# A change to a kernel

A Trainium2 kernel in raw Bass. Each change is traced through the code before it is run; then its result is given, and at the end why.

## The inputs

From the reference program:

~~~python
D_MODEL = 1024
BATCH = 1
SEQ = 256
DEPTH = 2
N_MIXERS = 2
N_LAYERS_A = (DEPTH + 1) // 2
N_LAYERS_B = DEPTH // 2
A_HEADS = 4
A_QK_DIM = D_MODEL // (2 * A_HEADS)
A_V_DIM = D_MODEL // A_HEADS
A_CHUNK = 128
A_HQ = A_HEADS * A_QK_DIM
A_HV = A_HEADS * A_V_DIM
A_IN_COLS = 2 * A_HQ + 2 * A_HV + 2 * A_HEADS
B_HEADS = 8
B_HEAD_DIM = D_MODEL // (2 * B_HEADS)
B_V_DIM = 2 * B_HEAD_DIM
B_ROT_DIM = B_HEAD_DIM // 4
ROPE_THETA = 500000.0
Q_BLOCK = 128
B_IN_COLS = 3 * D_MODEL
N_EXPERTS = 16
N_GROUPS = 4
EXPERTS_PER_GROUP = N_EXPERTS // N_GROUPS
TOP_K = 2
D_EXPERT = 512
MOE_BLOCK = 128
EPS = 1e-6
RW_HEADS = 8
RW_HEAD = 64
RW_DIM = RW_HEADS * RW_HEAD
RW_LORA_W = 64
RW_LORA_A = 64
RW_LORA_G = 128
RW_SPLITS = [RW_DIM, 2 * RW_DIM, 3 * RW_DIM, 3 * RW_DIM + RW_LORA_W,
             3 * RW_DIM + RW_LORA_W + RW_LORA_A]
SG_GROUPS = 4
SG_CHUNK = 128
SG_GROUP_DIM = 128
SG_DIM = SG_GROUPS * SG_GROUP_DIM
AB_IN_DIM = AB_SHIFT_DIM + 2 * SG_DIM
MLA_HEADS = 16
def setup_inputs(seed=0):
    out = dict(first_inputs(seed))
    for name, value in second_inputs(seed + 1).items():
        if name != "x":
            out[name + "_2"] = value
    return out
def setup_inputs(seed=0):
    import zlib
    import numpy as np
    out = dict(_drawn_inputs(seed))
    spreads = {}
    factors = {'a_h_norm': 3.146,
     'b_q_norm': 5.425,
     'b_k_norm': 7.773,
     'b_lam_k1': 2.699,
     'b_lam_k2': 3.351,
     'b_o_norm': 3.678,
     'rw_w2_2': 8.0,
     'rw_a0_2': 2.877,
     'rw_k_k_2': 8.0,
     'rw_k_a_2': 4.887,
     'rw_gn_g_2': 8.0,
     'rw_gn_b_2': 7.707,
     'sg_ln_g_2': 8.0,
     'sg_ln_b_2': 8.0,
     'sg_b_2': 2.749,
     'mla_q_norm_2': 8.0,
     'mla_kv_norm_2': 8.0,
     'moe_b_group_2': 8.0,
     'moe_b_expert_2': 8.0}
    for name, (base, spread) in spreads.items():
        noise = np.random.default_rng([zlib.crc32(name.encode()), seed]).standard_normal(out[name].shape)
        drawn = base * np.exp(spread * noise) if base else spread * noise
        out[name] = jnp.asarray(drawn.astype(out[name].dtype))
    for name, factor in factors.items():
        out[name] = (out[name] * factor).astype(out[name].dtype)
    return out
~~~

## The kernel

This version passes the check below. Parts that the changes do not touch are left out, as marked.

~~~python
from contextlib import ExitStack, contextmanager
import math
import numpy as np
import concourse.bass as bass
from concourse import mybir
F32 = mybir.dt.float32
I32 = mybir.dt.int32
ALU = mybir.AluOpType
ACT = mybir.ActivationFunctionType
AX_X = mybir.AxisListType.X
P = 128
D = 1024
KT = D // P
S = 256
TT = S // P
# ... lines 16 to 27 left out
RC = 32
# ... lines 29 to 76 left out
    names, at, parts = {}, 0, []
# ... lines 78 to 108 left out
def stage(nc, tag, names):
    names = names.split()
    with ExitStack() as held:
        sems = [held.enter_context(nc.semaphore(f"{tag}_{n}", num=STAGE_SEM0 + i)) for i, n in enumerate(names)]
        with nc.Block() as block:
            yield (block, *sems)
        nc.all_engine_barrier(sems_to_clear=range(STAGE_SEM0, STAGE_SEM0 + len(names)))
def linker(eng, sem):
    count = [0]
    def link(ins):
        count[0] += 1
        ins.then_inc(sem, 1)
        eng.wait_ge(sem, count[0])
    return link
def marker(eng, sem):
    count = [0]
    def mark(ins):
        count[0] += 1
        ins.then_inc(sem, 1)
        return count[0]
    def need(mark_no):
        eng.wait_ge(sem, mark_no)
    return mark, need
# ... lines 132 to 136 left out
        def sb(name, shape, dt=F32):
# ... lines 138 to 141 left out
        self.big = sb("scratch", [P, NBUF * BUF])
        self.B = [self.big[:, i * BUF:(i + 1) * BUF] for i in range(NBUF)]
        self.PS = ctx.enter_context(nc.psum_tensor("PS", [P, 8, BANK], F32))
# ... lines 145 to 149 left out
        self.act_rows = sb("act_rows", [P, 512])
        self.ada_win = sb("ada_windows", [P, KT, 63])
        self.ada_ones = sb("ada_ones", [P, 63])
        self.ident = sb("ident", [P, P])
        self.ones = sb("ones", [P, P])
        self.ones64 = sb("ones64", [P, P])
# ... lines 156 to 162 left out
        at, _ = VCOL[name]
        return self.vec[:, at + j:at + j + w]
    def const(self, name):
        at, w = self.cnames[name]
        return self.consts[:, at:at + w]
    def row(self, name, j=0, w=None):
        at, ww = RCOL[name]
# ... lines 170 to 172 left out
        _, a, b = self.plan[u].shape
# ... lines 174 to 190 left out
    out, at = [], 0
# ... lines 192 to 197 left out
def project(C, tag, tiles, units, evict, on="act", nb=4, loads=(), late={}, late_evict=None,
            vector=None, vector_end=None, scalar_at={}, tensor_at={}):
# ... lines 200 to 202 left out
    for i, (u, _, _, _) in enumerate(tiles):
# ... lines 204 to 208 left out
        def _(sp):
            for dst, src in loads:
                sp.dma_start(dst, src).then_inc(landed, 16)
            C.refill(sp, u0, units)
            if loads:
                sp.wait_ge(landed, 16 * len(loads))
# ... lines 215 to 248 left out
            def _(act):
                evictions(act)
        else:
            @block.vector
            def _(dve):
                evictions(dve)
        if late or vector:
            @block.vector
            def _(dve):
                link = linker(dve, chain)
                if vector:
                    vector(dve, link, evicted, aside, reply, landed)
                for i in sorted(late):
                    dve.wait_ge(summed, i + 1)
                    late_evict(link, i, C.PS[0:tiles[i][2], i % nb, 0:tiles[i][3]]).then_inc(late_evicted, 1)
                if vector_end:
                    vector_end(dve, link, evicted)
    C.used += units
def cm_tiles(C, u, x, cols=None, m=P, kt=KT, at=0):
# ... lines 268 to 271 left out
def tm_tiles(C, u, x, kt=KT, cols=slice(None)):
# ... lines 273 to 275 left out
def norm(C, tag, src, groups, per, mat, n, eps, sq, out, post=None, affine=None, center=None, floor=None,
         setup=None, loads=(), before=None):
    nc = C.nc
    v = lambda x: x if len(x.shape) == 3 else x.rearrange("p (j t) -> p j t", t=S)
    src, sq = v(src), v(sq)
# ... lines 281 to 292 left out
            def _(sp):
                for dst, s in loads:
                    sp.dma_start(dst, s).then_inc(landed, 16)
                sp.wait_ge(landed, 16 * len(loads))
# ... lines 297 to 375 left out
def modulated_norm(C, tag, gain, shift, scale, loads=(), before=None):
# ... lines 377 to 384 left out
def layer_norm(C, tag, src, g, b, loads=(), before=None):
# ... lines 386 to 392 left out
        def _(act):
            nc.scalar.activation(C.small[:, 8:16], C.v("c", 0, 8), ACT.Silu).then_inc(silu, 1)
        @block.vector
        def _(dve):
            nc.vector.memset(C.ada_ones[:, :], 0.0).then_inc(cleared, 1)
            nc.vector.memset(C.ada_win[:, :, :], 0.0).then_inc(cleared, 1)
            dve.wait_ge(silu, 1)
            dve.wait_ge(cleared, 2)
            nc.vector.memset(C.ada_ones[:, 31:32], 1.0)
            nc.vector.tensor_copy(C.ada_win[:, :, 31:32], C.small[:, 8:16].unsqueeze(2))
def ada_unit(C, pe, at, u, last_u=23):
# ... lines 404 to 415 left out
        last = C.nc.vector.tensor_scalar(acc, w[:, k, :], c, None, ALU.mult) if k == 0 else \
# ... lines 417 to 420 left out
def ada_finish(C, tag, units=0, first=0, n=24):
    nc = C.nc
    u0 = C.used
    rows = C.B[8][:, 512:1024]
# ... lines 425 to 427 left out
            def _(sp):
                C.refill(sp, u0, units)
        @block.scalar
        def _(act):
            act.wait_ge(summed, 1)
            nc.scalar.copy(rows, C.PS[:, ADA_BANK, :]).then_inc(taken, 1)
        @block.tensor
        def _(pe):
            for u in range(units):
                ada_unit(C, pe, u0 + u, first + u, first + units - 1)
            nc.tensor.transpose(C.PS[:, 0, 0:P], C.ident[:, :], C.ident[:, :]).then_inc(summed, 1)
            pe.wait_ge(taken, 1)
            for j in range(4):
                last = nc.tensor.transpose(C.PS[:, 1, j * P:(j + 1) * P], rows[:, j * P:(j + 1) * P], C.ident[:, :])
            last.then_inc(turned, 1)
        @block.vector
        def _(dve):
            link = linker(dve, chain)
            dve.wait_ge(turned, 1)
            got = C.PS[:, 1, :].rearrange("p (j g u) -> p u j g", g=4, u=32)[:, first:first + n]
            m = C.mod[:, 4 * first:4 * (first + n)]
            link(nc.vector.tensor_reduce(m.rearrange("p (u j) -> p u j", j=4), got, AX_X, ALU.add))
            nc.vector.tensor_tensor(m, m, C.v("b_ada", 4 * first, 4 * n), ALU.add)
# ... lines 451 to 459 left out
def attention(C, tag, items, scale, causal, maps, scores, values, combine, buf, mask):
# ... lines 461 to 464 left out
    E = [buf[:, i * W:(i + 1) * W].rearrange("p (m k) -> p m k", m=maps) for i in range(4)]
    at = 4 * W
# ... lines 467 to 473 left out
    bank = lambda i, w0, w1: C.PS[:, first[i % ahead]:first[i % ahead] + maps, w0:w1]
    with stage(nc, tag, "chain scored limit expd probs transposed probs_T pv_done out") as (
# ... lines 476 to 511 left out
        def _(dve):
            mark, need = marker(dve, chain)
            for i in range(n + 2):
                j = i - 2
                if i < n:
                    nk = nks[i]
                    dve.wait_ge(scored, i + 1)
                    if causal:
                        diag = bank(i, (nk - 1) * P, nk * P)
                        masked = mark(nc.vector.tensor_tensor(diag, diag, mask.unsqueeze(1).to_broadcast([P, maps, P]), ALU.add))
# ... lines 522 to 597 left out
    at = [i for i, x in enumerate(ML_UNITS) if x == "w"]
# ... lines 599 to 615 left out
        for n, at in enumerate(fold_at):
# ... lines 617 to 650 left out
        def _(act):
            act.wait_ge(abs_z, 1)
            nc.scalar.activation(tmp, tmp, ACT.Exp, scale=-1.0).then_inc(log1p, 1)
            act.wait_ge(log1p, 1)
            nc.scalar.activation(tmp, tmp, ACT.Ln, bias=1.0).then_inc(log1p, 1)
            act.wait_ge(u_ready, 2)
            nc.scalar.activation(emt, emt, ACT.Exp)
        @block.sync
        def _(sp):
            C.refill(sp, a0, 2)
        @block.tensor
        def _(pe):
            for x in range(2):
                ada_unit(C, pe, a0 + x, 12 + x)
            pe.wait_ge(u_ready, 1)
            for tt in range(TT):
                last = nc.tensor.transpose(C.PS[:, 0, 4 * tt:4 * tt + 4], u[:, tt * P:(tt + 1) * P], C.ident[0:4, 0:4])
            last.then_inc(u_T, 1)
# ... lines 669 to 675 left out
        def _(sp):
            C.refill(sp, a0 + 2, 10)
# ... lines 678 to 735 left out
        def _(act):
            for h in range(4):
                act.wait_ge(clamped, h + 1)
                nc.scalar.activation(Dm[h % 2], Dm[h % 2], ACT.Exp).then_inc(expd, 1)
# ... lines 740 to 755 left out
def diff_attention(C):
# ... lines 757 to 761 left out
    rot, mask, inv = m[:, 0:P], m[:, P:2 * P], m[:, 256:257]
# ... lines 763 to 777 left out
    half = float(np.nextafter(np.float32(math.pi), np.float32(0)))
# ... lines 779 to 808 left out
    with ExitStack() as held:
        squared, square_sum, logged, root, normed, scaled, turned, roped = (
# ... lines 811 to 880 left out
def mla(C):
# ... lines 882 to 890 left out
    rot, mask = m[:, 0:P], m[:, P:2 * P]
# ... lines 892 to 961 left out
def cross_attention(C, tag, src, gain, bias):
# ... lines 963 to 978 left out
    means, squares = C.PS[:, 4, 0:S], C.PS[:, 5, 0:S]
    with ExitStack() as held:
        mean_sum, centered, squared, square_sum, logged, root, scaled, normed = (
# ... lines 982 to 1069 left out
def route(C, tag, M, X, hier):
    nc = C.nc
    E, G = M.E, 4
# ... lines 1073 to 1080 left out
        at = o[0]
# ... lines 1082 to 1084 left out
    tmp, h1, h2, mk, sel, gs = take(E), take(E), take(E), take(E), take(E), take(E)
    pair = take(24)
# ... lines 1087 to 1091 left out
    with stage(nc, tag, "chain logits sig chosen ranks ex") as (block, chain, logits, sig, chosen, ranks, ex):
# ... lines 1093 to 1127 left out
        def _(dve):
# ... lines 1129 to 1144 left out
            gt = gs[:, :, 0:G]
# ... lines 1146 to 1195 left out
    live, before, key, hit, one = (o1(i) for i in range(5))
# ... lines 1197 to 1214 left out
def build_pick(nc, M, e, done):
    for tt in range(TT):
        for x in range(2):
            col = bass.ds(e + x, 1)
# ... lines 1219 to 1230 left out
        last = nc.tensor.transpose(C.PS[0:w, 3, tt * P:(tt + 1) * P], M.pick_w[:, tt, 0:w], C.ident[:, :])
# ... lines 1232 to 1237 left out
def row_product(C, x, ws, bank, col=slice(None), ks=None):
# ... lines 1239 to 1253 left out
        last = nc.tensor.transpose(C.PS[:, bank, f * P:f * P + w], M.act[0:w, f * P:(f + 1) * P], C.ident[0:w, 0:w])
# ... lines 1255 to 1259 left out
        last = nc.tensor.matmul(C.PS[:, bank, j * S:(j + 1) * S], M.yg[0:w, d * P:(d + 1) * P], gT[0:w, :],
                                start=True, stop=True)
# ... lines 1262 to 1266 left out
def experts(C, tag, M, sources, halves):
# ... lines 1268 to 1272 left out
    with stage(nc, tag, names) as (block, picked, gathered, taken, first_done, gate_done, up_done, silu_done, act_ready, act_turned,
                                   actT_ready, down_done, y_taken, scattered, added, gT_moved, chain):
        @block.sync
        def _(sp):
            with sp.Fori(0, pairs - 1) as i:
                for j in range(6):
                    v = u0 + RING + j
                    src = sources[j // 2](2 * i + (2 + j % 2))
                    sp.wait_ge(C.slot_free[v % RING], i + v // RING)
                    sp.dma_start(C.unit(v), src).then_inc(C.slot_loaded[v % RING], 16)
            C.refill(sp, u0 + 6 * (pairs - 1), 6)
# ... lines 1284 to 1325 left out
        def _(act):
            act.wait_ge(gathered, 1)
            take_gathered(C, M, P, taken)
            with act.Fori(0, pairs) as p:
# ... lines 1330 to 1341 left out
                for half in range(2):
                    act.wait_ge(down_done, 2 * p + (half + 1))
                    if half:
                        for j in range(4, 6):
                            act.sem_inc(C.freed(u0 + j), 1)
                    nc.scalar.copy(M.yg[:, half * 512:(half + 1) * 512], C.PS[:, 5 + half, :]).then_inc(y_taken, 1)
        @block.vector
        def _(dve):
            build_pick(nc, M, 0, picked)
            nc.vector.memset(M.gT, 0.0).then_inc(y_taken, 1)
            nc.vector.memset(M.yg, 0.0).then_inc(y_taken, 1)
            nc.vector.memset(M.yacc, 0.0).then_inc(added, 1)
            list_left(C, M, linker(dve, chain))
            with dve.Fori(0, pairs) as p:
# ... lines 1356 to 1359 left out
                for j in range(2, 4):
                    dve.sem_inc(C.freed(u0 + j), 1)
# ... lines 1362 to 1370 left out
def experts_left(C, tag, M, loads, gate, up):
    nc = C.nc
    names = "gate_in up_in down_in picked gathered taken gate_done silu_done act_ready act_turned actT_ready down_done y_taken scattered added"
    with stage(nc, tag, names) as (block, gate_in, up_in, down_in, picked, gathered, taken, gate_done, silu_done, act_ready, act_turned,
# ... lines 1375 to 1383 left out
        def _(sp):
            def body(n):
                e = entry(sp, 1, n, M.E - 1)
                parts = [(dst, src(e)) for dst, src in loads]
                sp.wait_ge(down_done, n + 1)
                for (dst, src), loaded in zip(parts, (gate_in, up_in, down_in)):
                    sp.dma_start(dst, src).then_inc(loaded, 16)
            blocks(sp, body)
        @block.tensor
        def _(pe):
            pe.sem_inc(down_done, 1)
            def body(n):
# ... lines 1396 to 1398 left out
                pe.wait_ge(taken, n + 1)
# ... lines 1400 to 1408 left out
                row_product(C, M.actT, [M.ow_down], 6, slice(512, 1024)).then_inc(down_done, 1)
                pe.wait_ge(y_taken, n + 1)
# ... lines 1411 to 1415 left out
        def _(act):
            def body(n):
# ... lines 1418 to 1425 left out
                nc.scalar.copy(M.yg[0:64, :], C.PS[0:64, 5:7, :].rearrange("p b n -> p (b n)")).then_inc(y_taken, 1)
            blocks(act, body)
        @block.vector
        def _(dve):
            dve.sem_inc(added, 1)
            def body(n):
                e, first = entry(dve, 1, n, M.E - 1), entry(dve, 9, n, S - 64)
                for tt in range(TT):
                    col = bass.ds(e, 1)
# ... lines 1435 to 1452 left out
def moe1(C, tag, l):
# ... lines 1454 to 1457 left out
    src = (lambda e: gu[e, :, 0:4, :], lambda e: gu[e, :, 4:8, :], lambda e: dn[e])
# ... lines 1459 to 1466 left out
def moe2(C, tag, l):
# ... lines 1468 to 1471 left out
    src = (lambda e: g[e], lambda e: u[e], lambda e: d[e])
# ... lines 1473 to 1479 left out
def mixer_ab_loads(C):
    t = C.t
    W, w2, g2 = C.B[3], C.B[9][:, 0:512], C.B[9][:, 512:1024]
    Hf = C.H[:, :, :].rearrange("p j t -> p (j t)")
# ... lines 1484 to 1489 left out
def mixer_ab(C, close):
    nc = C.nc
    B = C.B
    half = lambda b, i: tiles3(b, 4 * i, 4)
# ... lines 1494 to 1570 left out
    A, G = half(B[3], 0), half(B[3], 1)
# ... lines 1572 to 1581 left out
    KK, BV = half(B[5], 0), half(B[5], 1)
    K2, E = half(B[6], 0), half(B[6], 1)
    At, Bt, Kt, Rt = half(B[7], 0), half(B[7], 1), half(B[8], 0), half(B[8], 1)
    RN = half(B[8], 1)
    BON = A
    flat = lambda x: x.rearrange("p j t -> p (j t)")
    PC = C.small[:, 32:64].rearrange("p (j c) -> p j c", j=4)
    def decays(dve, link, evicted, aside, reply, landed):
# ... lines 1590 to 1592 left out
        link(nc.vector.memset(flat(E).rearrange("p (n c) -> p n c", c=RC)[:, :, 0:1], 0.0))
        dve.wait_ge(evicted, 4)
        link(nc.vector.tensor_scalar(LW, LW, -math.exp(-0.5), None, ALU.mult))
        link(nc.vector.tensor_tensor_scan(flat(CS), flat(E), flat(LW), 0.0, ALU.mult, ALU.add))
        nc.vector.tensor_tensor(LW, CS, LW, ALU.subtract)
        dve.wait_ge(evicted, 8)
        for j in range(4):
            last = nc.vector.tensor_scalar(K2[:, j, :], A[:, j, :], 1.0, C.v("rw_k_a_2", j), ALU.subtract, ALU.mult)
        link(last)
        link(nc.vector.scalar_tensor_tensor(K2, K2, 1.0, k, ALU.add, ALU.mult))
        for j in range(4):
            nc.vector.scalar_tensor_tensor(E[:, j, :], r[:, j, :], C.v("rw_r_k_2", j), K2[:, j, :], ALU.mult, ALU.mult)
    project(C, "rw_lora", tiles, 0, evict, vector=decays)
    def post(link, b):
        w = slice(2 * b, 2 * b + 2)
# ... lines 1608 to 1613 stand in the diff
        @block.tensor
        def _(pe):
            for j in range(4):
# ... lines 1617 to 1623 stand in the diff
                    for j in range(4):
                        last = nc.tensor.transpose(C.PS[:, 2 + 2 * n + tt, j * P:(j + 1) * P],
                                                   src[:, j, tt * P:(tt + 1) * P], C.ident[:, :])
                last.then_inc(turned, 1)
        @block.scalar
        def _(act):
            nc.scalar.activation(Bt, CS, ACT.Exp, scale=-1.0).then_inc(expd, 1)
            nc.scalar.activation(Rt, CS, ACT.Exp).then_inc(expd, 1)
            nc.scalar.activation(At, LW, ACT.Exp).then_inc(expd, 1)
            act.wait_ge(expd, 3)
            for n, dst in enumerate((Vtok, Btok, Ktok)):
                act.wait_ge(turned, n + 1)
                nc.scalar.copy(dst, C.PS[:, 2 + 2 * n:4 + 2 * n, :])
        @block.vector
        def _(dve):
# ... lines 1639 to 1650 stand in the diff
    OT, NT = m8(B[1][:, 0:1024]), m8(B[1][:, 1024:2048])
    X0 = m8(B[9][:, 0:1024])
# ... lines 1653 to 1839 stand in the diff
        link(last)
    def post(link, b):
        w = slice(2 * b, 2 * b + 2)
        for j in range(2 * b, 2 * b + 2):
            last = nc.vector.scalar_tensor_tensor(YI[:, j, :], YI[:, j, :], C.v("rw_gn_g_2", j), RN[:, j, :], ALU.mult, ALU.mult)
        link(last)
        link(nc.vector.tensor_tensor(YI[:, w, :], YI[:, w, :], BON[:, w, :], ALU.add))
        nc.vector.tensor_tensor(MIX[:, w, :], YI[:, w, :], G[:, w, :], ALU.mult)
    norm(C, "rw_gn", YT, 4, 1, C.ones64[:, :], 64, GN_EPS_COL, B[7][:, 0:1024], RN, post, center=YI, setup=setup)
    T = tiles3(B[0])
    project(C, "ab_out", cm_tiles(C, 0, MIX) + cm_tiles(C, 1, MIX), 2, add_alpha(C, T), on="dve",
            loads=cross_attention_loads(C))
    return T
def weight_plan(t):
# ... lines 1854 to 1878 left out
def two_blocks(nc, t, cnames, out):
    with ExitStack() as ctx:
        C = Chip(nc, t, ctx, cnames)
        C.plan = weight_plan(t)
        with stage(nc, "start", "landed") as (block, landed):
            @block.sync
            def _(sp):
                small = [(C.vec[:, :], t["vec"]), (C.ident[:, :], C.const("ident")), (C.ones[:, :], C.const("ones")),
                         (C.ones64[:, :], C.const("ones64")), (C.X[:, :, :], t["x_T"])] + mlstm_loads(C)
                for dst, src in small:
                    sp.dma_start(dst, src).then_inc(landed, 16)
                for v in range(RING):
                    C.load(sp, v)
                sp.wait_ge(landed, 16 * len(small))
            @block.vector
            def _(dve):
                for col, value in ((EPS_COL, EPS), (LN_EPS_COL, LN_EPS), (GN_EPS_COL, GN_EPS), (ONE_COL, 1.0)):
                    nc.vector.memset(C.small[:, col:col + 1], value)
# ... lines 1897 to 1916 left out
            def _(sp):
                sp.dma_start(out, C.X[:, :, :]).then_inc(stored, 16)
                sp.wait_ge(stored, 16)
def column(a):
    return np.ascontiguousarray(np.asarray(a, np.float32).reshape(-1, P).T)
def lay_out(x):
# ... lines 1923 to 1934 left out
    rows = []
# ... lines 1936 to 1971 left out
~~~

## The check

Each version is built for the chip and then run in the instruction-level simulator with its race detector on. The run must end, and the outputs must be finite and agree with the reference within bounds. A version can fail by a data race, a semaphore race, a deadlock, NaN or inf, wrong values, a read of memory that it has not written, or a refusal by the build. The simulator fills memory that was never written with NaN and refuses most reads of bytes that still belong to an earlier tile. The race detector takes semaphore waits and drains, with what follows from them, as order. Queue order serves between TensorE's matmuls and transposes, except in the row-tile case below; on another engine it does not order a compute instruction's write after an earlier compute instruction's read, whatever the distance. It also counts as data races, when nothing orders them, two engines on one PSUM bank and 32-partition quadrant, reads included; two matmuls from different row tiles of one tiling mode into one bank and quadrant; and two Pool instructions in which different Q7 cores both read or both write the same 16 partitions, the cores being counted from each operand's start partition. A wait on an engine's compute instruction covers its earlier compute instructions. Most reads of SBUF or PSUM bytes last written under another tensor's name are refused, padding included.

## Change 1, to the kernel above

~~~diff
--- before.py
+++ after.py
@@ -1608,6 +1608,9 @@
         link(nc.vector.tensor_tensor(KK[:, w, :], KK[:, w, :], RN[:, w, :], ALU.mult))
         nc.vector.tensor_tensor(BV[:, w, :], KK[:, w, :], A[:, w, :], ALU.mult)
     norm(C, "rw_kkn", KK, 4, 1, C.ones64[:, :], 1, None, At, RN, post, floor=1e-12)
+    Bs, Ks = BV, K2
+    by_chunk = lambda x: x.rearrange("p j (c u) -> p j c u", u=RC)
+    to_end = PC.unsqueeze(3).to_broadcast([P, 4, S // RC, RC])
     Btok, Ktok = (B[4][:, i * 1024:(i + 1) * 1024].rearrange("p (t c) -> p t c", t=TT) for i in range(2))
     Htok, Vtok = (B[2][:, i * 1024:(i + 1) * 1024].rearrange("p (t c) -> p t c", t=TT) for i in range(2))
     with stage(nc, "rw_scale", "chain expd bonus made turned") as (block, chain, expd, bonus, made, turned):
@@ -1617,7 +1620,7 @@
                 last = nc.tensor.matmul(C.PS[:, j // 2, (j % 2) * S:(j % 2 + 1) * S], C.ones64[:, :], E[:, j, :],
                                         start=True, stop=True)
             last.then_inc(bonus, 1)
-            for n, src in enumerate((v, Bt, Kt)):
+            for n, src in enumerate((v, Bs, Ks)):
                 if n:
                     pe.wait_ge(made, n)
                 for tt in range(TT):
@@ -1639,12 +1642,15 @@
             link = linker(dve, chain)
             dve.wait_ge(expd, 1)
             link(nc.vector.tensor_tensor(Kt, K2, Bt, ALU.mult))
-            nc.vector.tensor_tensor(Bt, BV, Bt, ALU.mult).then_inc(made, 2)
+            link(nc.vector.tensor_tensor(Bt, BV, Bt, ALU.mult))
+            dve.wait_ge(expd, 2)
+            link(nc.vector.tensor_copy(PC, by_chunk(Rt)[:, :, :, RC - 1]))
+            nc.vector.tensor_tensor(by_chunk(Bs), by_chunk(Bt), to_end, ALU.mult).then_inc(made, 1)
+            nc.vector.tensor_tensor(by_chunk(Ks), by_chunk(Kt), to_end, ALU.mult).then_inc(made, 1)
             dve.wait_ge(bonus, 1)
             nc.vector.tensor_tensor(BON, C.PS[:, 0:2, :].rearrange("p b (h t) -> p (b h) t", t=S), v, ALU.mult)
+            nc.vector.tensor_tensor(Rt, r, Rt, ALU.mult)
             dve.wait_ge(expd, 3)
-            link(nc.vector.tensor_copy(PC, flat(Rt).rearrange("p (j c u) -> p j c u", j=4, u=RC)[:, :, :, RC - 1]))
-            nc.vector.tensor_tensor(Rt, r, Rt, ALU.mult)
             nc.vector.scalar_tensor_tensor(At, At, -1.0, KK, ALU.mult, ALU.mult)
     m8 = lambda x: x.rearrange("p (h c) -> p h c", c=P)
     UM, UT = m8(B[0][:, 0:1024]), m8(B[0][:, 1024:2048])
@@ -1653,187 +1659,276 @@
     Hf = C.H[:, :, :].rearrange("p j t -> p (j t)")
     WT = m8(Hf[:, 0:1024])
     masks = [Hf[:, 1024 + i * P:1024 + (i + 1) * P] for i in range(5)]
-    m_d, m_dT, m_oT, m_ltT, m_leT = (x.unsqueeze(1).to_broadcast([P, 8, P]) for x in masks)
-    ident8 = C.ident[:, :].unsqueeze(1).to_broadcast([P, 8, P])
+    m_d, m_dT, m_oT, m_ltT, m_leT = (x.unsqueeze(1).to_broadcast([P, 4, P]) for x in masks)
+    ident4 = C.ident[:, :].unsqueeze(1).to_broadcast([P, 4, P])
     MB, MK = (b.rearrange("p (t h c) -> p t h c", t=TT, h=8) for b in (B[5], B[6]))
-    GT = At
+    Gtok = [C.act_rows[:, :], B[9][:, 0:512]]
     Y, Zs = UM, UT
-    def bank8(b):
-        return C.PS[:, b:b + 2, :].rearrange("p b (h c) -> p (b h) c", c=P)
-    for tb in range(TT):
-        tc = slice(tb * P, (tb + 1) * P)
-        rows = [(slice(64 * (i // 4), 64 * (i // 4) + 64), i % 4) for i in range(8)]
-        hcol = [slice(P * (i % 4) + 64 * (i // 4), P * (i % 4) + 64 * (i // 4) + 64) for i in range(8)]
-        def products(pe, bank, lhs, rhs):
-            for i, (rw, pair) in enumerate(rows):
-                last = nc.tensor.matmul(bank8(bank)[:, i, :], lhs[rw, pair, tc], rhs[rw, pair, tc], start=True, stop=True)
-            return last
-        def each(bank, lhs, rhs):
-            for i in range(8):
-                last = nc.tensor.matmul(bank8(bank)[:, i, 0:rhs.shape[2]], lhs[:, i, :], rhs[:, i, :], start=True, stop=True)
-            return last
-        with stage(nc, f"rw_mat{tb}", "chain product masked turned") as (block, chain, product, masked, turned):
-            @block.tensor
-            def _(pe):
-                products(pe, 0, Bt, At).then_inc(product, 1)
-                products(pe, 2, At, Bt).then_inc(product, 1)
-                products(pe, 4, Kt, At).then_inc(product, 1)
-                products(pe, 6, Bt, Rt).then_inc(product, 1)
-                pe.wait_ge(masked, 1)
-                products(pe, 0, Kt, Rt).then_inc(product, 1)
-                pe.wait_ge(masked, 2)
-                for j in range(4):
-                    last = nc.tensor.transpose(C.PS[:, 2, j * P:(j + 1) * P], At[:, j, tc], C.ident[:, :])
-                last.then_inc(turned, 1)
-                pe.wait_ge(masked, 3)
-                for i in range(8):
-                    last = nc.tensor.matmul(C.PS[:, 4, i * 64:(i + 1) * 64], NT[:, i, :], Vtok[:, tb, hcol[i]], start=True, stop=True)
-                last.then_inc(turned, 1)
-            @block.vector
-            def _(dve):
-                link = linker(dve, chain)
-                dve.wait_ge(product, 1)
-                link(nc.vector.tensor_tensor(UT, bank8(0), m_dT, ALU.mult))
-                link(nc.vector.tensor_tensor(OT, bank8(0), m_oT, ALU.mult))
-                dve.sem_inc(masked, 1)
-                dve.wait_ge(product, 2)
-                link(nc.vector.tensor_tensor(UM, bank8(2), m_d, ALU.mult))
-                dve.sem_inc(masked, 1)
-                dve.wait_ge(product, 3)
-                link(nc.vector.tensor_tensor(NT, bank8(4), m_ltT, ALU.mult))
-                dve.sem_inc(masked, 1)
-                link(nc.vector.tensor_tensor(WT, UT, ident8, ALU.add))
-                dve.wait_ge(product, 5)
-                link(nc.vector.tensor_tensor(MB[:, tb, :, :], bank8(6), m_leT, ALU.mult))
-                link(nc.vector.tensor_tensor(MK[:, tb, :, :], bank8(0), m_leT, ALU.mult))
-            @block.scalar
-            def _(act):
-                act.wait_ge(turned, 1)
-                for hh in range(2):
-                    nc.scalar.copy(X0[:, 4 * hh:4 * hh + 4, 0:64],
-                                   C.PS[:, 2, :].rearrange("p (j c) -> p j c", c=P)[:, :, 64 * hh:64 * hh + 64])
-                act.wait_ge(turned, 2)
-                nc.scalar.copy(X0[:, :, 64:128], C.PS[:, 4, :].rearrange("p (i c) -> p i c", c=64))
-        with stage(nc, f"rw_inv{tb}", "chain squared grown taken taken_T applied solved gturned") as (
-                block, chain, squared, grown, taken, taken_T, applied, solved, gturned):
-            @block.tensor
-            def _(pe):
-                for n in range(3):
-                    if n:
-                        pe.wait_ge(taken_T, n)
-                    last = each(0, UT, UM)
-                    if n < 2:
-                        last = each(2, UM, UT)
-                    last.then_inc(squared, 1)
-                    pe.wait_ge(taken, n + 1)
-                    if n:
-                        pe.wait_ge(grown, n)
-                    each(4, UM, WT).then_inc(applied, 1)
-                pe.wait_ge(grown, 3)
-                each(0, WT, X0).then_inc(applied, 1)
-                pe.wait_ge(solved, 2)
-                each(2, OT, Y).then_inc(applied, 1)
-                pe.wait_ge(solved, 4)
-                each(4, WT, Zs).then_inc(applied, 1)
-                pe.wait_ge(solved, 5)
-                gt = X0.rearrange("p h c -> p (h c)")
-                for j in range(4):
-                    last = nc.tensor.transpose(C.PS[:, 6, j * P:(j + 1) * P], gt[:, j * P:(j + 1) * P], C.ident[:, :])
-                last.then_inc(gturned, 1)
-            @block.scalar
-            def _(act):
-                for n in range(3):
-                    act.wait_ge(squared, n + 1)
-                    if n:
-                        act.wait_ge(applied, n)
-                    nc.scalar.copy(UM, bank8(0)).then_inc(taken, 1)
-                for n, (dst, b) in enumerate(((Y, 0), (Zs, 2))):
-                    act.wait_ge(applied, 4 + n)
-                    nc.scalar.copy(dst[:, 0:4, :], bank8(b)[:, 0:4, :]).then_inc(solved, 1)
-                act.wait_ge(gturned, 1)
-                nc.scalar.copy(GT[:, :, tc], C.PS[:, 6, :].rearrange("p (j c) -> p j c", c=P))
-            @block.vector
-            def _(dve):
-                link = linker(dve, chain)
-                for n in range(3):
-                    if n < 2:
-                        dve.wait_ge(squared, n + 1)
-                        if n:
-                            dve.wait_ge(applied, n)
-                        nc.vector.tensor_copy(UT, bank8(2)).then_inc(taken_T, 1)
-                    dve.wait_ge(applied, n + 1)
-                    link(nc.vector.tensor_tensor(WT, WT, bank8(4), ALU.add))
-                    dve.sem_inc(grown, 1)
-                for n, (dst, b) in enumerate(((Y, 0), (Zs, 2))):
-                    dve.wait_ge(applied, 4 + n)
-                    nc.vector.tensor_copy(dst[:, 4:8, :], bank8(b)[:, 4:8, :]).then_inc(solved, 1)
-                dve.wait_ge(applied, 6)
-                g = X0.rearrange("p h c -> p (h c)")[:, 0:512].rearrange("p (j x c) -> p x j c", x=2, c=64)
-                hh = Htok[:, tb, :].rearrange("p (j x c) -> p x j c", x=2, c=64)
-                for x in range(2):
-                    ys, ps = Y[:, 4 * x:4 * x + 4, :], bank8(4)[:, 4 * x:4 * x + 4, :]
-                    link(nc.vector.tensor_tensor(g[:, x], ys[:, :, 0:64], ps[:, :, 0:64], ALU.add))
-                    link(nc.vector.tensor_tensor(hh[:, x], ys[:, :, 64:128], ps[:, :, 64:128], ALU.add))
-                dve.sem_inc(solved, 1)
-    ST = B[0][:, 0:512].rearrange("p (j c) -> p j c", c=P)
-    TMP = B[0][:, 512:1024].rearrange("p (j c) -> p j c", c=P)
-    DEC = B[0][:, 1024:1536].rearrange("p (j c) -> p j c", c=P)
-    YT, YI = half(B[1], 0), half(B[1], 1)
-    bd = C.ones64[:, :].unsqueeze(1).to_broadcast([P, 4, P])
-    ps4 = lambda b, rw=slice(0, P): C.PS[rw, b, :].rearrange("p (j c) -> p j c", c=P)
-    with stage(nc, "rw_seq", "chain state read sa update shown intra") as (block, chain, state, read, sa, update, shown, intra):
+    NC = S // RC
+    PCc = PC.rearrange("p j c -> p c j")
+    hcol = [slice(P * (i % 4) + 64 * (i // 4), P * (i % 4) + 64 * (i // 4) + 64) for i in range(8)]
+    rows = [(slice(64 * (i // 4), 64 * (i // 4) + 64), i % 4) for i in range(8)]
+    hs = [slice(0, 4), slice(4, 8)]
+    def bank(b):
+        return C.PS[:, b, :].rearrange("p (h c) -> p h c", c=P)
+    names = ("chain product ut um ot w_begun nt mb mk squared taken applied grown turned x0_ready solved finished")
+    with stage(nc, "rw_tri", names) as (block, chain, product, ut, um, ot, w_begun, nt, mb, mk, squared, taken, applied, grown,
+                                        turned, x0_ready, solved, finished):
+        bk = lambda tb, b: (b - 2 * tb) % 8
         @block.tensor
         def _(pe):
-            for c in range(S // RC):
-                tb, at = divmod(c * RC, P)
-                rw = slice(at, at + RC)
-                col = slice(c * RC, (c + 1) * RC)
-                pe.wait_ge(state, c + 1)
+            def products(tb, b, lhs, rhs):
+                tc = slice(tb * P, (tb + 1) * P)
                 for j in range(4):
-                    last = nc.tensor.matmul(ps4(0, rw)[:, j, :], GT[:, j, col], ST[:, j, :], start=True, stop=True)
-                last.then_inc(read, 1)
+                    for g in range(2):
+                        rw, pair = rows[4 * g + j]
+                        last = nc.tensor.matmul(bank(bk(tb, b) + g)[:, j, :], lhs[rw, pair, tc], rhs[rw, pair, tc],
+                                                start=True, stop=True)
+                        if j == 3:
+                            last.then_inc(product, 1)
+            def each(tb, b, g, lhs, rhs):
                 for j in range(4):
-                    jc = slice(j * P, (j + 1) * P)
-                    nc.tensor.matmul(ps4(1)[:, j, :], Ktok[rw, tb, jc], Vtok[rw, tb, jc], start=(j == 0), stop=False)
-                pe.wait_ge(sa, c + 1)
+                    last = nc.tensor.matmul(bank(bk(tb, b) + g)[:, j, :], lhs[:, 4 * g + j, :], rhs[:, 4 * g + j, :],
+                                            start=True, stop=True)
+                return last
+            def squares(tb, n):
+                for g in range(2):
+                    if n == 0:
+                        pe.wait_ge(ut, 2 * tb + g + 1)
+                        pe.wait_ge(um, 2 * tb + g + 1)
+                    else:
+                        pe.wait_ge(taken, 10 * tb + 4 * n - 2 + 2 * g)
+                    if n < 2:
+                        last = each(tb, 2, g, UM, UT)
+                    if n == 0:
+                        pe.wait_ge(ot, 2 * tb + g + 1)
+                    each(tb, 0, g, UT, UM).then_inc(squared, 1)
+            def applications(tb, n):
+                for g in range(2):
+                    pe.wait_ge(taken, 10 * tb + (9 + g if n == 2 else 4 * n + 1 + 2 * g))
+                    if n == 0:
+                        pe.wait_ge(nt, 2 * tb + g + 1)
+                        pe.wait_ge(w_begun, 2 * tb + g + 1)
+                    else:
+                        pe.wait_ge(grown, 6 * tb + 2 * n - 1 + g)
+                    each(tb, 4, g, UM, WT).then_inc(applied, 1)
+            def core(tb):
+                squares(tb, 0)
+                applications(tb, 0)
+                squares(tb, 1)
+                pe.wait_ge(mb, 2 * tb + 2)
+                products(tb, 6, Kt, Rt)
+                applications(tb, 1)
+                squares(tb, 2)
+                pe.wait_ge(mk, 2 * tb + 2)
                 for j in range(4):
-                    jc = slice(j * P, (j + 1) * P)
-                    last = nc.tensor.matmul(ps4(1)[:, j, :], Btok[rw, tb, jc], Htok[rw, tb, jc], start=False, stop=(j == 3))
-                last.then_inc(update, 1)
-                for j in range(4):
-                    last = nc.tensor.matmul(C.PS[:, 2 + j // 2, (j % 2) * S + c * RC:(j % 2) * S + (c + 1) * RC],
-                                            ST[:, j, :], Rt[:, j, col], start=True, stop=True)
-                last.then_inc(shown, 1)
-            for tb in range(TT):
+                    last = nc.tensor.transpose(C.PS[:, bk(tb, 6), j * P:(j + 1) * P], At[:, j, tb * P:(tb + 1) * P], C.ident[:, :])
+                last.then_inc(turned, 1)
                 for i in range(8):
-                    o = C.PS[64 * (i // 4):64 * (i // 4) + 64, 4 + (i % 4) // 2, ((i % 4) % 2) * S + tb * P:((i % 4) % 2) * S + (tb + 1) * P]
-                    hc = slice(P * (i % 4) + 64 * (i // 4), P * (i % 4) + 64 * (i // 4) + 64)
-                    nc.tensor.matmul(o, Htok[:, tb, hc], MB[:, tb, i, :], start=True, stop=False)
-                    last = nc.tensor.matmul(o, Vtok[:, tb, hc], MK[:, tb, i, :], start=False, stop=True)
-            last.then_inc(intra, 1)
+                    last = nc.tensor.matmul(C.PS[:, bk(tb, 6) + 1, i * 64:(i + 1) * 64], NT[:, i, :], Vtok[:, tb, hcol[i]],
+                                            start=True, stop=True)
+                last.then_inc(turned, 1)
+                applications(tb, 2)
+                pe.wait_ge(x0_ready, 3 * tb + 3)
+                for g in range(2):
+                    pe.wait_ge(grown, 6 * tb + 5 + g)
+                    each(tb, 0, g, WT, X0).then_inc(applied, 1)
+            def across(tb):
+                for g in range(2):
+                    pe.wait_ge(solved, 4 * tb + 1 + g)
+                    each(tb, 2, g, OT, Y).then_inc(applied, 1)
+            def back(tb):
+                for g in range(2):
+                    pe.wait_ge(solved, 4 * tb + 3 + g)
+                    each(tb, 4, g, WT, Zs).then_inc(applied, 1)
+            products(0, 0, Bt, At)
+            products(0, 2, At, Bt)
+            products(0, 4, Kt, At)
+            products(0, 6, Bt, Rt)
+            core(0)
+            products(1, 0, Bt, At)
+            across(0)
+            products(1, 2, At, Bt)
+            back(0)
+            products(1, 4, Kt, At)
+            pe.wait_ge(finished, 2)
+            products(1, 6, Bt, Rt)
+            core(1)
+            across(1)
+            back(1)
         @block.vector
         def _(dve):
-            link = linker(dve, chain)
-            link(nc.vector.memset(ST, 0.0))
-            dve.sem_inc(state, 1)
-            for c in range(S // RC):
-                tb, at = divmod(c * RC, P)
-                rw = slice(at, at + RC)
-                dve.wait_ge(read, c + 1)
-                link(nc.vector.tensor_tensor(Htok[rw, tb, :], Htok[rw, tb, :], C.PS[rw, 0, :], ALU.add))
-                dve.sem_inc(sa, 1)
-                decay = PC[:, :, c:c + 1].to_broadcast([P, 4, P])
-                nc.vector.tensor_tensor(TMP, ST, decay, ALU.mult)
-                link(nc.vector.tensor_tensor(DEC, bd, decay, ALU.mult))
-                dve.wait_ge(update, c + 1)
-                link(nc.vector.tensor_tensor(DEC, ps4(1), DEC, ALU.mult))
-                dve.wait_ge(shown, c + 1)
-                link(nc.vector.tensor_tensor(ST, TMP, DEC, ALU.add))
-                dve.sem_inc(state, 1)
-            dve.wait_ge(intra, 1)
-            t4 = lambda b: C.PS[:, b:b + 2, :].rearrange("p b (h t) -> p (b h) t", t=S)
-            link(nc.vector.tensor_copy(YT, t4(4)))
-            link(nc.vector.tensor_tensor(YT, YT, t4(2), ALU.add))
+            mark, need = marker(dve, chain)
+            for tb in range(TT):
+                def masked(src, b, g, mask, dst, done):
+                    dve.wait_ge(product, 10 * tb + b + g + 1)
+                    nc.vector.tensor_tensor(dst, bank(bk(tb, min(b, 6)) + g), mask, ALU.mult).then_inc(done, 1)
+                def grow(n):
+                    for g in range(2):
+                        dve.wait_ge(applied, 12 * tb + 2 * n + g + 1)
+                        nc.vector.tensor_tensor(WT[:, hs[g], :], WT[:, hs[g], :], bank(bk(tb, 4) + g), ALU.add).then_inc(grown, 1)
+                for g in range(2):
+                    masked(Bt, 0, g, m_dT, UT[:, hs[g], :], ut)
+                    masked(At, 2, g, m_d, UM[:, hs[g], :], um)
+                    masked(Bt, 0, g, m_oT, OT[:, hs[g], :], ot)
+                for g in range(2):
+                    masked(Kt, 4, g, m_ltT, NT[:, hs[g], :], nt)
+                dve.wait_ge(w_begun, 2 * tb + 2)
+                for g in range(2):
+                    masked(Bt, 6, g, m_leT, MB[:, tb, hs[g], :], mb)
+                grow(0)
+                for g in range(2):
+                    masked(Kt, 8, g, m_leT, MK[:, tb, hs[g], :], mk)
+                grow(1)
+                grow(2)
+                for n, (dst, b) in enumerate(((Y, 0), (Zs, 2))):
+                    dve.wait_ge(applied, 12 * tb + 8 + 2 * n)
+                    dve.wait_ge(solved, 4 * tb + 2 * n + 1)
+                    nc.vector.tensor_copy(dst[:, hs[1], :], bank(bk(tb, b) + 1)).then_inc(solved, 1)
+                gt = Gtok[tb].rearrange("p (j x c) -> p x j c", x=2, c=64)
+                ht = Htok[:, tb, :].rearrange("p (j x c) -> p x j c", x=2, c=64)
+                for g in range(2):
+                    dve.wait_ge(applied, 12 * tb + 11 + g)
+                    ys, ps = Y[:, hs[g], :], bank(bk(tb, 4) + g)
+                    nc.vector.tensor_tensor(gt[:, g], ys[:, :, 0:64], ps[:, :, 0:64], ALU.add)
+                    last = mark(nc.vector.tensor_tensor(ht[:, g], ys[:, :, 64:128], ps[:, :, 64:128], ALU.add))
+                    need(last)
+                    dve.sem_inc(finished, 1)
+        @block.gpsimd
+        def _(pool):
+            for tb in range(TT):
+                for g in range(2):
+                    pool.wait_ge(ut, 2 * tb + g + 1)
+                    nc.gpsimd.tensor_tensor(WT[:, hs[g], :], UT[:, hs[g], :], ident4, ALU.add).then_inc(w_begun, 1)
+        @block.scalar
+        def _(act):
+            for tb in range(TT):
+                for n in range(3):
+                    for g in range(2):
+                        act.wait_ge(squared, 6 * tb + 2 * n + g + 1)
+                        nc.scalar.copy(UM[:, hs[g], :], bank(bk(tb, 0) + g)).then_inc(taken, 1)
+                        if n < 2:
+                            nc.scalar.copy(UT[:, hs[g], :], bank(bk(tb, 2) + g)).then_inc(taken, 1)
+                act.wait_ge(turned, 2 * tb + 1)
+                for g in range(2):
+                    nc.scalar.copy(X0[:, hs[g], 0:64], bank(bk(tb, 6))[:, :, 64 * g:64 * g + 64]).then_inc(x0_ready, 1)
+                act.wait_ge(turned, 2 * tb + 2)
+                nc.scalar.copy(X0[:, :, 64:128], C.PS[:, bk(tb, 6) + 1, :].rearrange("p (i c) -> p i c", c=64)).then_inc(x0_ready, 1)
+                for n, (dst, b) in enumerate(((Y, 0), (Zs, 2))):
+                    act.wait_ge(applied, 12 * tb + 7 + 2 * n)
+                    nc.scalar.copy(dst[:, hs[0], :], bank(bk(tb, b))).then_inc(solved, 1)
+    MT = B[0].rearrange("p (t q j k) -> p t q j k", t=TT, q=4, j=4)
+    US = B[1].rearrange("p (t q j v) -> p t q j v", t=TT, q=4, j=4)
+    DG = B[7].rearrange("p (c j k) -> p c j k", c=NC, j=4)
+    DGt = B[7].rearrange("p (t q j k) -> p t q j k", t=TT, q=4, j=4)
+    unit = Hf[:, 0:64]
+    YT, YI = half(B[8], 0), half(B[1], 1)
+    half_rows = [slice(0, 64), slice(64, 128)]
+    names = "chain united diagonal added_u made_m u_taken m_taken extra r_ready stepped state shown y_taken"
+    with stage(nc, "rw_seq", names) as (block, chain, united, diagonal, added_u, made_m, u_taken, m_taken, extra, r_ready, stepped,
+                                        state, shown, y_taken):
+        @block.tensor
+        def _(pe):
+            for src, dst in ((Ktok, Vtok), (Btok, Htok)):
+                for tb in range(TT):
+                    for j in range(4):
+                        for x in range(2):
+                            hc = hcol[4 * x + j]
+                            for q in range(4):
+                                rw = slice(RC * q, RC * (q + 1))
+                                last = nc.tensor.matmul(C.PS[half_rows[x], 4 + q, tb * S + j * 64:tb * S + (j + 1) * 64],
+                                                        src[rw, tb, hc], dst[rw, tb, hc],
+                                                        start=(src is Ktok and tb == 0 and j == 0), stop=(src is Btok))
+            last.then_inc(added_u, 1)
+            for tb in range(TT):
+                for j in range(4):
+                    for x in range(2):
+                        hc = hcol[4 * x + j]
+                        for q in range(4):
+                            rw = slice(RC * q, RC * (q + 1))
+                            last = nc.tensor.matmul(C.PS[half_rows[x], q, tb * S + j * 64:tb * S + (j + 1) * 64],
+                                                    Gtok[tb][rw, hc], Btok[rw, tb, hc], start=True, stop=True)
+            last.then_inc(made_m, 1)
+            pe.wait_ge(u_taken, 4)
+            for tb in range(TT):
+                for j in range(4):
+                    for x in range(2):
+                        last = nc.tensor.matmul(C.PS[half_rows[x], 6 + j // 2, (j % 2) * S + tb * P:(j % 2) * S + (tb + 1) * P],
+                                                Gtok[tb][:, hcol[4 * x + j]], MB[:, tb, 4 * x + j, :], start=True, stop=True)
+            last.then_inc(extra, 1)
+            pe.wait_ge(m_taken, 4)
+            def within(tb, j):
+                for src, m in ((Htok, MB), (Vtok, MK)):
+                    for x in range(2):
+                        nc.tensor.matmul(C.PS[half_rows[x], 2 * x + j // 2, (j % 2) * S + tb * P:(j % 2) * S + (tb + 1) * P],
+                                         src[:, tb, hcol[4 * x + j]], m[:, tb, 4 * x + j, :],
+                                         start=(src is Htok and tb == 0 and j % 2 == 0), stop=False)
+            def show(c):
+                t, q = divmod(c - 1, 4)
+                for j in range(4):
+                    for x in range(2):
+                        at = (j % 2) * S + c * RC
+                        last = nc.tensor.matmul(C.PS[half_rows[x], 2 * x + j // 2, at:at + RC], US[half_rows[x], t, q, j, :],
+                                                Rt[half_rows[x], j, c * RC:(c + 1) * RC], start=False, stop=True)
+                return last
+            for c in range(1, NC - 1):
+                t, q = divmod(c, 4)
+                t0, q0 = divmod(c - 1, 4)
+                for x in range(2):
+                    if c > 1:
+                        pe.wait_ge(state, 2 * (c - 1) - 1 + x)
+                    for j in range(4):
+                        last = nc.tensor.matmul(C.PS[half_rows[x], 4 + x, (c % 2) * S + j * 64:(c % 2) * S + (j + 1) * 64],
+                                                MT[half_rows[x], t, q, j, :], US[half_rows[x], t0, q0, j, :], start=True, stop=True)
+                    last.then_inc(stepped, 1)
+                if c <= 4:
+                    for j in range(2):
+                        within((c - 1) // 2, 2 * ((c - 1) % 2) + j)
+                else:
+                    if c == 5:
+                        pe.wait_ge(r_ready, 2)
+                    for d in range(3):
+                        show(3 * (c - 5) + d + 1) if 3 * (c - 5) + d + 1 < c else None
+            pe.wait_ge(state, 2 * (NC - 2))
+            for c in range(5, NC):
+                last = show(c)
+            last.then_inc(shown, 1)
+        @block.scalar
+        def _(act):
+            act.wait_ge(added_u, 1)
+            for q in range(4):
+                nc.scalar.copy(US[:, :, q, :, :], C.PS[:, 4 + q, :].rearrange("p (t j v) -> p t j v", t=TT, j=4)).then_inc(u_taken, 1)
+            act.wait_ge(shown, 1)
+            nc.scalar.copy(YT[64:128, :, :], C.PS[64:128, 2:4, :].rearrange("p b (j t) -> p (b j) t", t=S))
+        @block.gpsimd
+        def _(pool):
+            nc.gpsimd.tensor_tensor(unit, C.ident[:, 0:64], C.ident[:, 64:128], ALU.add).then_inc(united, 1)
+            pool.wait_ge(united, 1)
+            nc.gpsimd.tensor_tensor(DG, unit.unsqueeze(1).unsqueeze(1).to_broadcast([P, NC, 4, 64]),
+                                    PCc.unsqueeze(3).to_broadcast([P, NC, 4, 64]), ALU.mult).then_inc(diagonal, 1)
+        @block.vector
+        def _(dve):
+            dve.wait_ge(diagonal, 1)
+            dve.wait_ge(made_m, 1)
+            for q in (1, 2, 3, 0):
+                nc.vector.tensor_tensor(MT[:, :, q, :, :], C.PS[:, q, :].rearrange("p (t j k) -> p t j k", t=TT, j=4),
+                                        DGt[:, :, q, :, :], ALU.add).then_inc(m_taken, 1)
+            dve.wait_ge(u_taken, 4)
+            for c in range(1, NC - 1):
+                t, q = divmod(c, 4)
+                for x in range(2):
+                    dve.wait_ge(stepped, 2 * (c - 1) + x + 1)
+                    s = US[half_rows[x], t, q, :, :]
+                    nc.vector.tensor_tensor(s, s, C.PS[half_rows[x], 4 + x, (c % 2) * S:(c % 2 + 1) * S].rearrange(
+                        "p (j v) -> p j v", v=64), ALU.add).then_inc(state, 1)
+                if c == 1:
+                    dve.wait_ge(extra, 1)
+                if c <= 2:
+                    b = c - 1
+                    nc.vector.tensor_tensor(Rt[:, 2 * b:2 * b + 2, :], Rt[:, 2 * b:2 * b + 2, :],
+                                            C.PS[:, 6 + b, :].rearrange("p (j t) -> p j t", t=S), ALU.add).then_inc(r_ready, 1)
+            dve.wait_ge(shown, 1)
+            nc.vector.tensor_copy(YT[0:64, :, :], C.PS[0:64, 0:2, :].rearrange("p b (j t) -> p (b j) t", t=S))
     def setup(link):
         for j in range(4):
             last = nc.vector.tensor_scalar(BON[:, j, :], BON[:, j, :], C.v("rw_gn_b_2", j), None, ALU.add)
~~~

### Trace

1. Hunks in order.
 - Before `rw_scale`: new names `Bs = BV` (B[5]), `Ks = K2` (B[6]), `by_chunk`, `to_end` (a broadcast of PC).
 - `rw_scale` tensor: transposes now take `(v, Bs, Ks)`.
 - `rw_scale` vector: PC copied after `expd` 2; Bs and Ks written, each with `made` +1; Rt multiply moved up.
 - `rw_mat`/`rw_inv` replaced by one stage `rw_tri`: 17 semaphores, banks rotated by `bk`, Pool now builds WT, Gtok in act_rows and B[9].
 - `rw_seq` rewritten: MT in B[0], US in B[1], DG in B[7], `unit` in Hf, YT in B[8], banks 0-7 cut by row and column tiles.

2. `rw_scale`, vector. Is Rt complete when PC is copied? ScalarE issues Bt, Rt, At with `expd` 1, 2, 3, and the copy stands behind `dve.wait_ge(expd, 2)`. The copy is linked, so it is finished before `nc.vector.tensor_tensor(Rt, r, Rt, ALU.mult)` overwrites Rt. K2 and BV are read by the linked Kt and Bt operations before Ks and Bs are written over them. Those hazards close on `link`.

3. `rw_scale`, tensor. For n=1 the wait is `made` 1, incremented by the Bs write; for n=2 it is `made` 2, by the Ks write. Both increments come from one queue. The transposes use banks 2-7 while VectorE reads banks 0 and 1 for BON. No bank is shared.

4. `rw_tri`, product counts. Each `products` call gives two increments, one per g. For tb=0 the calls b=0, 2, 4, 6 and the second 6 give 1-2, 3-4, 5-6, 7-8, 9-10. `masked` waits on `10 * tb + b + g + 1`: 1, 3, 5, 7, 9 for g=0. For tb=1, `bk` gives banks 6, 0, 2, 4. Rows 0-63 go to bank b and rows 64-127 to bank b+1, so different row tiles do not share a bank. Counts agree.

5. `rw_tri`, first square. PE at tb=0, n=0, g=0 waits for `ut` 1 and `um` 1, issues `each(tb, 2, g, UM, UT)` into bank 2, waits for `ot` 1, and issues `each(tb, 0, g, UT, UM).then_inc(squared, 1)` into bank 0. The VectorE reads of banks 0 and 2 are covered by ut, um and ot. ScalarE then runs `act.wait_ge(squared, 6 * tb + 2 * n + g + 1)`, value 1, copies bank 0 to UM[0:4] (`taken` 1), and copies bank 2 to UT[0:4] (`taken` 2).

6. Who still reads UT[0:4] at that point? PE has finished, by squared 1. Pool also reads it: `pool.wait_ge(ut, 2 * tb + g + 1)` and then `nc.gpsimd.tensor_tensor(WT[:, hs[g], :], UT[:, hs[g], :], ident4, ALU.add).then_inc(w_begun, 1)`. Is there a path from this read to the ScalarE write of UT? The only completion signal is w_begun. It is waited for in two places: PE `applications` with n=0, and `dve.wait_ge(w_begun, 2 * tb + 2)` on VectorE.

7. Test both paths. PE calls `squares(tb, 0)` before `applications(tb, 0)`, so squared 1 and 2 are given with no w_begun wait behind them. VectorE waits for w_begun after both rounds of ut/um/ot and after NT; PE's ot wait needs only increments made earlier than that. ScalarE has no w_begun wait. The chain is DVE ut -> PE squared -> ACT write on one side and DVE ut -> Pool read on the other, with no join. The Trainium skill's overview says the engines have independent instruction streams and synchronize only through semaphores. Pool read and ScalarE write of UT[0:4] are unordered; the same holds for g=1 (squared 2) and for tb=1 (squared 7 and 8).

8. Could the later copies be affected too? For n=1 the ScalarE write follows squared 3, and `squares(0, 1)` stands after `applications(0, 0)`, which waited for w_begun. So only the n=0 writes are exposed, and those occur on every pass of tb.

9. `solved` counts. ScalarE gives solved 1 after `applied` 7; PE `across` g=0 then gives applied 9; ScalarE n=1 waits for 9 and increments solved again. VectorE's increment for Y[4:8] waits for applied 8 and solved 1. PE's g=1 wait for solved 2 can be met by either the VectorE increment or the second ScalarE one, since nothing orders them. That is an ambiguous wait too, and later in the stage than step 7.

10. Gtok. Gtok[1] lies over X0[0:4] in B[9]. It is written at tb=1 after applied 23, when both WT by X0 products (19 and 20) have completed. Gtok[0] in act_rows is fully written before `rw_seq` reads it. The overlap does no harm.

11. `rw_seq`, updates. Four 32-row tiles write four banks 4+q, and the x halves are different column quadrants. `start` is set once per bank and half, for Ktok, tb=0, j=0. Matrices for M go to banks 0-3 by q likewise. `extra` enters banks 6 and 7 after `u_taken` 4. Steps use banks 4+x; for c=2, x=0 the wait is `state` 1, which covers the VectorE read of the other half of bank 4.

12. `rw_seq`, display. `within` sets start at tb=0, j%2==0, once per bank and half, after m_taken 4. `show` uses row tile x with banks 2x and 2x+1, so row tiles stay in separate banks. Rt is awaited by `r_ready` 2. At the end ScalarE reads banks 2-3 on partitions 64-127 and VectorE banks 0-1 on 0-63. Pool writes unit, waits for `united`, and then DG; it touches no PSUM. No fault met here.

13. Ranking. The earliest fault is the unordered Pool read and ScalarE write of UT at the first square, missing an order on every schedule. The ambiguous `solved` wait comes later in the same stage. The forecast is a reported data race on B[0], columns 1024 onward, in `rw_tri`.

Verdict before the run: it fails with a data race (chance of passing: 4 in 100).

### Result

The version failed with a data race.

~~~text
RaceCondition: Single-core race (core 0)
WRITE(scratch) without proper synchronization with prior op READ(scratch) which is Pool instruction #6, but this WRITE is only synchronized with Pool instructions through #4.
Prior Instruction I-5982 :  PL TensorTensor wait:S[rw_tri_ut]>=1 out=[dt.float32@H_set:[[2048, 128], [1, 512]]] in=[dt.float32@scratch_set+1024:[[20480, 128], [1, 512]], dt.float32@ident_set:[[128, 128], [0, 4], [1, 128]]] op=AluOpType.add  update:S[rw_tri_w_begun]++1
Current Instruction I-5993 : ACT TensorCopy out=[dt.float32@scratch_set+1024:[[20480, 128], [1, 512]]] in=[dt.float32@PS_set+1024:[[4096, 128], [1, 512]]]  update:S[rw_tri_taken]++1
~~~

## Why change 1 failed

Another version passed the same check. Against the failing version (the hunks that bear on the fault; 2 others are left out):

~~~diff
--- before.py
+++ after.py
@@ -1671,9 +1671,9 @@
     hs = [slice(0, 4), slice(4, 8)]
     def bank(b):
         return C.PS[:, b, :].rearrange("p (h c) -> p h c", c=P)
-    names = ("chain product ut um ot w_begun nt mb mk squared taken applied grown turned x0_ready solved finished")
+    names = ("chain product ut um ot w_begun nt mb mk squared taken applied grown turned x0_ready solved_a solved_d finished")
     with stage(nc, "rw_tri", names) as (block, chain, product, ut, um, ot, w_begun, nt, mb, mk, squared, taken, applied, grown,
-                                        turned, x0_ready, solved, finished):
+                                        turned, x0_ready, solved_a, solved_d, finished):
         bk = lambda tb, b: (b - 2 * tb) % 8
         @block.tensor
         def _(pe):
@@ -1735,11 +1735,11 @@
                     each(tb, 0, g, WT, X0).then_inc(applied, 1)
             def across(tb):
                 for g in range(2):
-                    pe.wait_ge(solved, 4 * tb + 1 + g)
+                    pe.wait_ge((solved_a, solved_d)[g], 2 * tb + 1)
                     each(tb, 2, g, OT, Y).then_inc(applied, 1)
             def back(tb):
                 for g in range(2):
-                    pe.wait_ge(solved, 4 * tb + 3 + g)
+                    pe.wait_ge((solved_a, solved_d)[g], 2 * tb + 2)
                     each(tb, 4, g, WT, Zs).then_inc(applied, 1)
             products(0, 0, Bt, At)
             products(0, 2, At, Bt)
@@ -1773,7 +1773,6 @@
                     masked(Bt, 0, g, m_oT, OT[:, hs[g], :], ot)
                 for g in range(2):
                     masked(Kt, 4, g, m_ltT, NT[:, hs[g], :], nt)
-                dve.wait_ge(w_begun, 2 * tb + 2)
                 for g in range(2):
                     masked(Bt, 6, g, m_leT, MB[:, tb, hs[g], :], mb)
                 grow(0)
@@ -1783,12 +1782,13 @@
                 grow(2)
                 for n, (dst, b) in enumerate(((Y, 0), (Zs, 2))):
                     dve.wait_ge(applied, 12 * tb + 8 + 2 * n)
-                    dve.wait_ge(solved, 4 * tb + 2 * n + 1)
-                    nc.vector.tensor_copy(dst[:, hs[1], :], bank(bk(tb, b) + 1)).then_inc(solved, 1)
+                    nc.vector.tensor_copy(dst[:, hs[1], :], bank(bk(tb, b) + 1)).then_inc(solved_d, 1)
                 gt = Gtok[tb].rearrange("p (j x c) -> p x j c", x=2, c=64)
                 ht = Htok[:, tb, :].rearrange("p (j x c) -> p x j c", x=2, c=64)
                 for g in range(2):
                     dve.wait_ge(applied, 12 * tb + 11 + g)
+                    if g == 0:
+                        dve.wait_ge(solved_a, 2 * tb + 2)
                     ys, ps = Y[:, hs[g], :], bank(bk(tb, 4) + g)
                     nc.vector.tensor_tensor(gt[:, g], ys[:, :, 0:64], ps[:, :, 0:64], ALU.add)
                     last = mark(nc.vector.tensor_tensor(ht[:, g], ys[:, :, 64:128], ps[:, :, 64:128], ALU.add))
@@ -1807,6 +1807,8 @@
                     for g in range(2):
                         act.wait_ge(squared, 6 * tb + 2 * n + g + 1)
                         nc.scalar.copy(UM[:, hs[g], :], bank(bk(tb, 0) + g)).then_inc(taken, 1)
+                        if n == 0:
+                            act.wait_ge(w_begun, 2 * tb + g + 1)
                         if n < 2:
                             nc.scalar.copy(UT[:, hs[g], :], bank(bk(tb, 2) + g)).then_inc(taken, 1)
                 act.wait_ge(turned, 2 * tb + 1)
@@ -1816,7 +1818,7 @@
                 nc.scalar.copy(X0[:, :, 64:128], C.PS[:, bk(tb, 6) + 1, :].rearrange("p (i c) -> p i c", c=64)).then_inc(x0_ready, 1)
                 for n, (dst, b) in enumerate(((Y, 0), (Zs, 2))):
                     act.wait_ge(applied, 12 * tb + 7 + 2 * n)
-                    nc.scalar.copy(dst[:, hs[0], :], bank(bk(tb, b))).then_inc(solved, 1)
+                    nc.scalar.copy(dst[:, hs[0], :], bank(bk(tb, b))).then_inc(solved_a, 1)
     MT = B[0].rearrange("p (t q j k) -> p t q j k", t=TT, q=4, j=4)
     US = B[1].rearrange("p (t q j v) -> p t q j v", t=TT, q=4, j=4)
     DG = B[7].rearrange("p (c j k) -> p c j k", c=NC, j=4)
@@ -1890,7 +1893,7 @@
                     for d in range(3):
                         show(3 * (c - 5) + d + 1) if 3 * (c - 5) + d + 1 < c else None
             pe.wait_ge(state, 2 * (NC - 2))
-            for c in range(5, NC):
+            for c in range(6, NC):
                 last = show(c)
             last.then_inc(shown, 1)
         @block.scalar
~~~

In `rw_tri`, one event, `ut` 1, releases two users of UT[0:4]. Pool waits `pool.wait_ge(ut, 2 * tb + g + 1)`, reads UT to build WT and increments `w_begun`. PE squares, increments `squared` to 1, and ScalarE executes `nc.scalar.copy(UT[:, hs[g], :], bank(bk(tb, 2) + g))`.

The message names this pair: I-5982 reads `scratch_set+1024`, and I-5993 writes the same 512 columns from `PS_set+1024`, which is bank 2. In the failing version `w_begun` is awaited only by PE in `applications` and by VectorE after NT. Neither wait precedes `squared` 1, so the write is synchronized with Pool only through #4, while the read is #6.

The repair puts `act.wait_ge(w_begun, 2 * tb + g + 1)` before the n=0 UT copy: 1 and 2, then 3 and 4 for tb=1. That makes the overwrite follow the read, a cure and not a silencing. The VectorE wait could go, because `grow(0)` follows `applied`, whose matmuls waited for `w_begun`.

The rule comes from the message and from the Trainium skill's architecture overview: engines run in parallel, joined only by semaphores, and unsynchronized access to the same memory is a real hazard. On a chip Pool could read squared values and build a wrong WT; not run.

The trace in hindsight. The forecast was right. Steps 5 to 7 decided it, and the message confirms their pair for tb=0, g=0; g=1 and tb=1 were not run.

Step 12 is false: "No fault met here". With NC = 8, the loop at c=6 calls `show(4)` and `show(5)`, and the tail `for c in range(5, NC)` calls `show(5)` again with `start=False`, so chunk 5's state term is added twice. The passing version starts the tail at 6. That fault was not reached in the failing run.

Step 9's second fault holds by the code: `solved` 2 can come from either engine. It was not run. The passing version lacks it, since `solved_a` and `solved_d` each have one incrementing engine, and `solved_a` 2 guards Y[0:4].

To carry over. When a side engine takes over a read of a buffer that another engine later overwrites in place, look for that reader's completion on the path to the first overwrite. Where a loop issues accumulating matmuls early, list its indices against the tail's so that none is issued twice.
